# A change to a kernel

A Trainium2 kernel in raw Bass. Each change is traced through the code before it is run; then its result is given, and at the end why.

## The inputs

From the reference program:

~~~python
D_MODEL = 1024
BATCH = 1
SEQ = 1024
DEPTH = 2
DEC_BATCH = 8
DEC_SEQ = 16
PAST_LEN = 512
CHUNK = 64
N_A_LAYERS = DEPTH // 2
N_B_LAYERS = DEPTH - N_A_LAYERS
A_HEADS = 8
A_DQK = D_MODEL // 16
A_DV = D_MODEL // A_HEADS
A_QK_WIDTH = A_HEADS * A_DQK
A_V_WIDTH = A_HEADS * A_DV
A_IN_WIDTH = 2 * A_QK_WIDTH + 2 * A_V_WIDTH + 2 * A_HEADS
GATE_CAP = 15.0
B_HEADS = 16
B_HD = D_MODEL // B_HEADS
Q_BLOCK = 128
KVF_WIDTH = 2 * D_MODEL + B_HEADS
D_FF = ((8 * D_MODEL // 3 + 255) // 256) * 256
EPS = 1e-6
kernel_name = "yoco_mlstm_fox_stream_step"
_drawn_inputs = setup_inputs
def setup_inputs(seed: int = 0) -> dict:
    key = jax.random.key(seed)
    ks = jax.random.split(key, 24)
    f32 = jnp.float32
    def nrm(k, shape, scale=1.0):
        return scale * jax.random.normal(k, shape, f32)
    def w(k, shape, fan_in):
        return jax.random.normal(k, shape, f32) * fan_in ** -0.5
    def gain(k, shape):
        return 1.0 + 0.05 * jax.random.normal(k, shape, f32)
    return dict(
        x_prompt=nrm(ks[0], (BATCH, SEQ, D_MODEL)),
        x_sample=nrm(ks[1], (DEC_BATCH, DEC_SEQ, D_MODEL)),
        cache_k=nrm(ks[2], (DEC_BATCH, PAST_LEN, B_HEADS, B_HD)),
        cache_v=nrm(ks[3], (DEC_BATCH, PAST_LEN, B_HEADS, B_HD)),
        cache_logf=jax.nn.log_sigmoid(jax.random.uniform(ks[4], (DEC_BATCH, PAST_LEN, B_HEADS), f32, 1.0, 4.0)),
        state_c=nrm(ks[5], (DEC_BATCH, N_A_LAYERS, A_HEADS, A_DV, A_DQK), 0.3),
        state_n=nrm(ks[6], (DEC_BATCH, N_A_LAYERS, A_HEADS, A_DQK), 0.3),
        state_m=jax.random.uniform(ks[7], (DEC_BATCH, N_A_LAYERS, A_HEADS), f32, -1.0, 1.0),
        g_mix=gain(ks[8], (DEPTH, D_MODEL)),
        g_ffn=gain(ks[9], (DEPTH, D_MODEL)),
        w_in_a=w(ks[10], (N_A_LAYERS, D_MODEL, A_IN_WIDTH), D_MODEL),
        b_i_a=nrm(ks[11], (N_A_LAYERS, A_HEADS), 0.1),
        b_f_a=jax.random.uniform(ks[12], (N_A_LAYERS, A_HEADS), f32, 3.0, 6.0),
        g_head_a=gain(ks[13], (N_A_LAYERS, A_V_WIDTH)),
        w_out_a=w(ks[14], (N_A_LAYERS, A_V_WIDTH, D_MODEL), A_V_WIDTH),
        g_kv=gain(ks[15], (D_MODEL,)),
        w_kvf=w(ks[16], (D_MODEL, KVF_WIDTH), D_MODEL),
        b_f_b=jax.random.uniform(ks[17], (B_HEADS,), f32, 1.0, 4.0),
        g_k=gain(ks[18], (B_HD,)),
        w_qg_b=w(ks[19], (N_B_LAYERS, D_MODEL, 2 * D_MODEL), D_MODEL),
        g_q_b=gain(ks[20], (N_B_LAYERS, B_HD)),
        w_o_b=w(ks[21], (N_B_LAYERS, D_MODEL, D_MODEL), D_MODEL),
        w_gu=w(ks[22], (DEPTH, D_MODEL, 2 * D_FF), D_MODEL),
        w_down=w(ks[23], (DEPTH, D_FF, D_MODEL), D_FF),
    )
def setup_inputs(seed=0):
    import zlib
    import numpy as np
    out = dict(_drawn_inputs(seed))
    spreads = {}
    factors = {'cache_logf': 4.176, 'g_q_b': 8.0}
    for name, (base, spread) in spreads.items():
        noise = np.random.default_rng([zlib.crc32(name.encode()), seed]).standard_normal(out[name].shape)
        drawn = base * np.exp(spread * noise) if base else spread * noise
        out[name] = __import__('jax').numpy.asarray(drawn.astype(out[name].dtype))
    for name, factor in factors.items():
        out[name] = (out[name] * factor).astype(out[name].dtype)
    return out
~~~

## The kernel

This version passes the check below. Parts that the changes do not touch are left out, as marked.

~~~python
import concourse.bass as bass
from concourse import mybir
from contextlib import ExitStack, contextmanager
fp32 = mybir.dt.float32
fp32r = mybir.dt.float32r
ACT = mybir.ActivationFunctionType
ALU = mybir.AluOpType
AX = mybir.AxisListType
P = 128
D = 1024
SEQ = 1024
DEC_BATCH, DEC_SEQ, PAST = 8, 16, 512
T_ALL = SEQ + DEC_BATCH * DEC_SEQ
NT = T_ALL // P
NP = SEQ // P
# ... lines 16 to 20 left out
B_H, B_HD = 16, 64
B_PAIRS = B_H // 2
# ... lines 23 to 647 left out
def log_sigmoid_act(act, u, w, ready_exp, exp_done, ready_ln, ln_done):
    act.wait_ge(*ready_exp)
    act.activation(u, u, ACT.Exp, scale=-1.0).then_inc(exp_done, 1)
    act.wait_ge(*ready_ln)
    act.activation(w[1], w[0], ACT.Ln).then_inc(ln_done, 1)
def log_sigmoid_dve(dve, c, z, u, w, lw, abs_done, exp_done, sum_done, ln_done):
    dve.scalar_tensor_tensor(u, z, -1.0, z, ALU.mult, ALU.max).then_inc(abs_done, 1)
    dve.wait_ge(exp_done, 1)
# ... lines 656 to 664 left out
def mlstm_gates(nc, g, gates_d, b_i, b_f, state_m, m_prompt, m_sample):
    NG = NP + DEC_BATCH
    with Scope(nc, "mgates") as s:
# ... lines 668 to 674 left out
        chain_sem, scaled, tanh_done, abs_done, exp_done, sum_done, ln_done = (s.sem(n) for n in (
# ... lines 676 to 684 left out
        with nc.Block() as block:
# ... lines 686 to 720 left out
            def _(act):
# ... lines 722 to 724 left out
                log_sigmoid_act(act, u[:, :], (w[:, :], lw[:, :]), (abs_done, 1), exp_done, (sum_done, 1), ln_done)
# ... lines 726 to 730 left out
            def _(dve):
# ... lines 732 to 738 left out
                log_sigmoid_dve(dve, c, lf[:, :], u[:, :], w[:, :], lw[:, :], abs_done, exp_done, sum_done, ln_done)
# ... lines 740 to 782 left out
def mlstm(nc, g, qkvo, h_d, running, c_out, n_out, state_c=None, state_n=None):
# ... lines 784 to 787 left out
    with Scope(nc, tag) as s:
# ... lines 789 to 797 left out
        names = ("ones", "tok_done", "qg_done", "k8_done", "wsv_done", "turned", "t_copied", "bias_ready",
                 "arg_done", "exp_done", "score_ready", "st_done", "num_ready", "num_done",
                 "state_ready", "state_done", "h_done", "stored", "chain", "rounded")
        (ones, tok_done, qg_done, k8_done, wsv_done, turned, t_copied, bias_ready,
         arg_done, exp_done, score_ready, st_done, num_ready, num_done,
# ... lines 803 to 832 left out
        def exists(i):
            return not isinstance(i, int) or 0 <= i < N_C
        def ahead(i, slot, j, n):
            return (i, slot, j + n) if j + n < A_PAIRS else (i + 1, 1 - slot, j + n - A_PAIRS)
        def loads(i, slot):
            return (i - slot) * 8 + 16 if SLOTS == 2 else 16
        with nc.Block() as block:
# ... lines 840 to 894 left out
            def _(pe):
# ... lines 896 to 981 left out
                def chunk(i, slot):
                    for j in range(A_PAIRS):
                        if j and exists(i + 1):
                            turn(i + 1, 1 - slot, j - 1)
                        ni, nslot, nj = ahead(i, slot, j, 2)
                        if exists(ni):
                            bias(ni, nslot, nj)
                        ni, nslot, nj = ahead(i, slot, j, 1)
                        if exists(ni):
                            scores(ni, nslot, nj)
# ... lines 992 to 1021 left out
            def _(act):
# ... lines 1023 to 1028 left out
                def exponent(i, j):
                    act.wait_ge(arg_done, i * A_PAIRS + j + 1)
                    act.activation(arg[:, j], arg[:, j], ACT.Exp).then_inc(exp_done, 1)
# ... lines 1032 to 1045 left out
                def chunk(i, slot):
                    for j in range(A_PAIRS):
                        u = i * A_PAIRS + j
                        if j and exists(i + 1):
                            copy_turned(i + 1, 1 - slot, j - 1)
                        ni, _, nj = ahead(i, slot, j, 2)
                        if exists(ni):
                            exponent(ni, nj)
# ... lines 1054 to 1061 left out
                        if j == A_PAIRS - 1 and exists(i - 1):
# ... lines 1063 to 1079 left out
            def _(dve):
# ... lines 1081 to 1100 left out
                def weighted_scores(i, slot, j):
                    u = i * A_PAIRS + j
                    dve.wait_ge(exp_done, u + 1)
# ... lines 1104 to 1115 left out
                def chunk(i, slot):
                    for j in range(A_PAIRS):
                        u = i * A_PAIRS + j
                        if j == 1:
                            if exists(i - 1):
                                finish(i - 1, 1 - slot)
                            if exists(i + 1):
                                token_factors(i + 1, 1 - slot)
                        ni, nslot, nj = ahead(i, slot, j, 2)
                        if exists(ni):
                            argument(ni, nslot, nj)
                        ni, nslot, nj = ahead(i, slot, j, 1)
                        if exists(ni):
                            weighted_scores(ni, nslot, nj)
# ... lines 1130 to 1164 left out
def fox_gates(nc, g, gates_d, b_f, cache_logf, logf_prompt, logf_sample, ncp_d, ncd_d):
    with Scope(nc, "fgates") as s:
# ... lines 1167 to 1170 left out
        loaded, filled, made, own_made, abs_done, exp_done, sum_done, ln_done, lf_done, out_turned, out_copied, turned, copied, cum_done, stored, chain_sem, wide_made = (
            s.sem(n) for n in ("loaded", "filled", "made", "own_made", "abs", "exp", "sum", "ln", "lf_done", "out_turned", "out_copied",
                               "turned", "copied", "cum_done", "stored", "chain", "wide"))
        banks = [s.ps(f"turn{i}", [P, CB]) for i in range(2)]
        outp = s.ps("outp", [P, NT, B_H])
        with nc.Block() as block:
            @block.sync
            def _(sp):
                sp.dma_start(lf[:, :], gates_d).then_inc(loaded, 16)
                sp.dma_start(bias[:, :], b_f.rearrange("(h o) -> h o", o=1)).then_inc(loaded, 16)
                for k in range(DEC_BATCH):
                    sp.dma_start(cached[:, k], cache_logf[k].rearrange("(t p) h -> p t h", p=P)).then_inc(loaded, 16)
                sp.wait_ge(cum_done, 1)
                sp.dma_start(ncp_d, ncp[:, :]).then_inc(stored, 16)
                sp.wait_ge(out_copied, 1)
                sp.dma_start(logf_prompt[0].rearrange("(t p) h -> p t h", p=P), out[:, 0:NP, :]).then_inc(g.late_stored, 16)
                sp.dma_start(logf_sample.rearrange("s t h -> (s t) h"), out[:, NP, :]).then_inc(g.late_stored, 16)
                for k in range(DEC_BATCH):
                    sp.wait_ge(cum_done, 2 + k)
                    sp.dma_start(ncd_d[k], ncd[:, k:k + 1, :].to_broadcast((B_H, DEC_SEQ, DK))).then_inc(g.late_stored, 16)
                sp.wait_ge(stored, 16)
            @block.gpsimd
            def _(pool):
                pool.memset(ones[:, :], 1.0).then_inc(filled, 1)
                pool.memset(g.own[:, :], 1.0).then_inc(filled, 1)
                pool.memset(wide[:, :, :], 0.0).then_inc(filled, 1)
                pool.wait_ge(filled, 3)
                pool.affine_select(out=g.own[:, :], in_=g.own[:, :], compare_op=ALU.is_ge, fill=0.0,
                                   base=0, pattern=[[-DEC_SEQ, DEC_BATCH]], channel_multiplier=1).then_inc(own_made, 1)
                pool.wait_ge(own_made, 1)
                pool.affine_select(out=g.own[:, :], in_=g.own[:, :], compare_op=ALU.is_ge, fill=0.0,
                                   base=DEC_SEQ - 1, pattern=[[DEC_SEQ, DEC_BATCH]], channel_multiplier=-1).then_inc(own_made, 1)
                pool.affine_select(out=wide[:, :, :], in_=wide[:, :, :], compare_op=ALU.is_ge, fill=NEG,
                                   base=0, pattern=[[-DEC_SEQ, DEC_BATCH], [-1, DEC_SEQ]], channel_multiplier=1).then_inc(made, 1)
            @block.scalar
            def _(act):
                log_sigmoid_act(act, u[:, :], (w[:, :], lw[:, :]), (abs_done, 1), exp_done, (sum_done, 1), ln_done)
                for k in range(DEC_BATCH):
                    act.wait_ge(turned, k + 1)
                    act.activation(lall[:, k, 0:PAST], banks[k % 2][0:B_H, :], ACT.Copy).then_inc(copied, 1)
            @block.vector
            def _(dve):
                c = Chain(dve, chain_sem)
                dve.wait_ge(loaded, 16 * (2 + DEC_BATCH))
                c.link(dve.tensor_scalar(lf[:, :], lf[:, :], bias[:, :], None, ALU.add))
                log_sigmoid_dve(dve, c, lf[:, :], u[:, :], w[:, :], lw[:, :], abs_done, exp_done, sum_done, ln_done)
                dve.sem_inc(lf_done, 1)
                dve.wait_ge(filled, 3)
                dve.tensor_tensor_scan(ncp[:, :], ones[:, 0:SEQ], lf[:, 0:SEQ], 0.0, ALU.mult, ALU.subtract).then_inc(cum_done, 1)
                c.link(dve.tensor_copy(lall[:, :, PAST:DK], lf[:, SEQ:T_ALL].rearrange("h (s t) -> h s t", t=DEC_SEQ)))
                for k in range(DEC_BATCH):
                    dve.wait_ge(copied, k + 1)
                    dve.tensor_tensor_scan(ncd[:, k, :], ones[:, 0:DK], lall[:, k, :], 0.0, ALU.mult, ALU.subtract).then_inc(cum_done, 1)
                dve.wait_ge(out_turned, 1)
                dve.tensor_copy(out[:, :, :], outp[:, :, :]).then_inc(out_copied, 1)
                dve.wait_ge(own_made, 2)
                dve.wait_ge(made, 1)
                c.link(dve.tensor_reduce(g.parity[:, :], g.own[:, :].rearrange("p (c e) -> p e c", e=2), axis=AX.X, op=ALU.add))
                c.link(dve.tensor_tensor(wide[:, :, :], wide[:, :, :], spread(g.own[:, :], DEC_SEQ), ALU.mult))
                c.link(dve.tensor_reduce(g.mask_new[:, :], wide[:, :, :].rearrange("p c k -> p k c"), axis=AX.X, op=ALU.add))
            @block.tensor
            def _(pe):
                pe.wait_ge(loaded, 16 * (2 + DEC_BATCH))
                for k in range(DEC_BATCH):
                    if k >= 2:
                        pe.wait_ge(copied, k - 1)
                    for t in range(PAST_T):
                        ins = pe.transpose(banks[k % 2][0:B_H, t * P:(t + 1) * P], cached[:, k, t, :], g.ident[:, :])
                    ins.then_inc(turned, 1)
                pe.wait_ge(lf_done, 1)
                for t in range(NT):
                    ins = pe.transpose(outp[:, t, :], lf[:, t * P:(t + 1) * P], g.ident[0:B_H, 0:B_H])
                ins.then_inc(out_turned, 1)
def fox_prompt(nc, g, q_d, k_prompt, v_prompt, ncp_d, o_d, cache_k):
    UNITS = 2 * NP
    CPP = P
    SLOTS = 2
    AHEAD, PROBS = 2, 4
    kv = k_prompt.rearrange("(t p) d -> p t d", p=P)
    vv = v_prompt.rearrange("(t p) d -> p t d", p=P)
# ... lines 1251 to 1257 stand in the diff
        for u in range(UNITS):
            if with_incoming and FIRST_IN <= u < FIRST_IN + len(IN):
                at, freed_at[0] = at + 1, freed_at[0] + 1
                incoming[u] = (IN[u - FIRST_IN], at, freed_at[0])
                bank = 0
            groups[u] = []
            for a in range(0, u // 2 + 1, 4):
                bank = 1 - bank
                at, freed_at[bank] = at + 1, freed_at[bank] + 1
                groups[u].append((bank, range(a, min(a + 4, u // 2 + 1)), at, freed_at[bank]))
        return groups, incoming, at, freed_at
    every, incoming, PER_PAIR, FREED = layout(True)
    final = layout(False)[0]
    last_in, last_in_freed = incoming[FIRST_IN + len(IN) - 1][1:]
    def groups(j, u):
        return (final if not exists(j + 1) else every)[u]
    def exists(j):
        return not isinstance(j, int) or 0 <= j < B_PAIRS
    def turned_count(j, n):
        return len(IN) + j * PER_PAIR + n
    def freed_count(j, bank, n):
        return (len(IN) if bank == 0 else 0) + j * FREED[bank] + n
    with Scope(nc, "fprompt") as s:
        kq = s.sb("kq", [P, 2, NP, CPP])
        twice = s.sb("twice", [P, 2, NP * 2, 2, B_HD])
        v, ncum = s.sb("v", [P, SLOTS, NP, CPP]), s.sb("ncum", [P, SLOTS, 2, SEQ])
        kk, kl = s.sb("kk", [P, SLOTS, 2, SEQ], fp32r), s.sb("kl", [P, SLOTS, 2, SEQ], fp32r)
        qq = s.sb("qq", [P, SLOTS, 2, SEQ], fp32r)
        ident_r, mask_r = s.sb("ident_r", [P, P], fp32r), s.sb("mask_r", [P, P], fp32r)
        prob, pt = s.sb("prob", [P, PROBS, SEQ]), s.sb("pt", [P, 2, NP, P])
        mx, rs, rinv = s.sb("mx", [P, PROBS]), s.sb("rs", [P, PROBS]), s.sb("rinv", [P, 2])
        o = s.sb("o", [P, SLOTS, NP, CPP])
        (k_loaded, q_loaded, turned, in_high, scores_ready, shifted, max_done, exp_done, pv_ready, o_done, chain_sem, made) = (
            s.sem(n) for n in ("k_loaded", "q_loaded", "turned", "in_high", "scores_ready", "shifted", "max_done",
                               "exp_done", "pv_ready", "o_done", "chain", "made"))
        doubled = s.sem("doubled")
        freed = [s.sem("freed_by_dve"), s.sem("freed_by_act")]
        nc_loaded, v_loaded, stored = ([s.sem(f"{n}{i}") for i in range(SLOTS)] for n in ("nc_loaded", "v_loaded", "stored"))
        settled = s.sem("settled")
        ps = [s.ps(f"scores{e}", [P, SEQ]) for e in range(2)]
        tb = [s.ps(f"turn{i}", [P, 4, P]) for i in range(2)]
        po = [s.ps(f"o_psum{e}", [P, B_HD]) for e in range(2)]
        def pairs(engine, body, chain=None):
            run(engine, B_PAIRS // SLOTS, lambda i: [body(SLOTS * i + slot, slot) for slot in range(SLOTS)],
                chain, peel_last=True, per=SLOTS * UNITS)
        def ahead(j, slot, u):
            return (j, slot, u + AHEAD) if u + AHEAD < UNITS else (j + 1, 1 - slot, u + AHEAD - UNITS)
        def before(j, slot, u):
            return (j, slot, u - 1) if u else (j - 1, 1 - slot, UNITS - 1)
        def copy_probs(engine, copy, bank, j, u):
            for b, tiles, n, _ in groups(j, u):
                if b != bank:
                    continue
                engine.wait_ge(turned, turned_count(j, n))
                if u >= 2 or not below(j, 1):
                    engine.wait_ge(pv_ready, j * UNITS + u - 1)
                copy(pt[:, u % 2, tiles[0]:tiles[-1] + 1, :], tb[bank][:, 0:len(tiles), :]).then_inc(freed[bank], 1)
        with nc.Block() as block:
            @block.sync
            def _(sp):
                def load_kq(j):
                    cols = bass.ds(j * CPP, CPP)
                    sp.dma_start(kq[:, 0], kv[:, :, cols]).then_inc(k_loaded, 16)
                    sp.dma_start(kq[:, 1], qv[:, :, cols]).then_inc(q_loaded, 16)
                def load(j, slot):
                    cols = bass.ds(j * CPP, CPP)
                    if exists(j + 1):
                        wait(sp, doubled, 4 * j + 4)
                        load_kq(j + 1)
                    if not below(j, SLOTS):
                        wait(sp, shifted, (j - 1) * UNITS)
                    for e in range(2):
                        sp.dma_start(ncum[:, slot, e, :], ncp_d[bass.ds(2 * j + e, 1), :].to_broadcast((P, SEQ))).then_inc(nc_loaded[slot], 16)
                    if not below(j, SLOTS):
                        wait(sp, pv_ready, (j - 1) * UNITS)
                    sp.dma_start(v[:, slot], vv[:, :, cols]).then_inc(v_loaded[slot], 16)
                load_kq(0)
                pairs(sp, load)
                for slot in range(SLOTS):
                    sp.wait_ge(v_loaded[slot], 16 * (B_PAIRS // SLOTS))
            @block.gpsimd
            def _(pool):
                def double(j):
                    if not below(j, 1):
                        wait(pool, turned, len(IN) if below(j, 2) else turned_count(j - 2, last_in))
                    for part in range(2):
                        wait(pool, (k_loaded, q_loaded)[part], j * 16 + 16)
                        src = kq[:, part].rearrange("p t (e d) -> p (t e) d", d=B_HD)
                        for r in range(2):
# ... lines 1347 to 1358 stand in the diff
            @block.tensor
            def _(pe):
                def turn_in(j, slot, item, bank_count):
                    part, e, h = item
                    pe.wait_ge(doubled, 4 * j + 2 * part + 2)
                    if bank_count is not None:
                        pe.wait_ge(freed[0], bank_count)
                    for m in range(4):
                        both = twice[:, part, 2 * (4 * h + m) + e].rearrange("p r d -> p (r d)")
                        ins = pe.transpose(tb[0][:, m, :], both, g.ident[:, :])
                    ins.then_inc(turned, 1)
                def scores(j, slot, u):
                    i, e = u // 2, u % 2
                    if u >= 2 or not below(j, 1):
                        pe.wait_ge(shifted, j * UNITS + u - 1)
                    if u == 0:
                        pe.wait_ge(freed[0], len(IN) if below(j, 1) else freed_count(j - 1, 0, last_in_freed))
                    qs, width = slice(i * P, (i + 1) * P), (i + 1) * P
                    for a in range(0, width, CB):
                        b = min(a + CB, width)
                        pe.matmul(ps[e][:, a:b], qq[:, slot, e, qs], kk[:, slot, e, a:b], start=True, stop=False)
                        pe.matmul(ps[e][:, a:b], qq[0:B_HD, slot, e, qs], kl[0:B_HD, slot, e, a:b], start=False, stop=(b < width))
                    pe.matmul(ps[e][:, width - P:width], ident_r[:, :], mask_r[:, :], start=False, stop=True).then_inc(scores_ready, 1)
                def turn(j, u):
                    pe.wait_ge(exp_done, j * UNITS + u + 1)
                    for bank, tiles, n, freed_n in groups(j, u):
                        if freed_n > 1 or bank == 0 or not below(j, 1):
                            pe.wait_ge(freed[bank], freed_count(j, bank, freed_n - 1))
                        for m, t in enumerate(tiles):
                            ins = pe.transpose(tb[bank][:, m, :], prob[:, u % PROBS, t * P:(t + 1) * P], g.ident[:, :])
                        ins.then_inc(turned, 1)
                def weigh(j, slot, u):
                    i, e = u // 2, u % 2
                    for bank, tiles, n, freed_n in groups(j, u):
                        pe.wait_ge(freed[bank], freed_count(j, bank, freed_n))
                    if u >= 2 or not below(j, 1):
                        pe.wait_ge(o_done, j * UNITS + u - 1)
                    if u == 0:
                        pe.wait_ge(v_loaded[slot], (j - slot) * 8 + 16)
                    for t in range(i + 1):
                        ins = pe.matmul(po[e][:, :], pt[:, u % 2, t, :], v[:, slot, t, e * B_HD:(e + 1) * B_HD], start=(t == 0), stop=(t == i))
                    ins.then_inc(pv_ready, 1)
                def pair(j, slot):
                    for u in range(UNITS):
                        if u in incoming and exists(j + 1):
                            item, n, freed_n = incoming[u]
                            turn_in(j + 1, 1 - slot, item, freed_count(j, 0, freed_n - 1))
                        nj, nslot, nu = ahead(j, slot, u)
                        if exists(nj):
                            scores(nj, nslot, nu)
                        turn(j, u)
                        bj, bslot, bu = before(j, slot, u)
                        if exists(bj):
                            weigh(bj, bslot, bu)
                pe.wait_ge(made, 2)
                for n, item in enumerate(IN):
                    turn_in(0, 0, item, n if n else None)
                for u in range(AHEAD):
                    scores(0, 0, u)
                pairs(pe, pair)
                weigh(B_PAIRS - 1, SLOTS - 1, UNITS - 1)
            @block.vector
            def _(dve):
                c = Chain(dve, chain_sem)
                def low_in(j, slot, item, n):
                    part, e, h = item
                    cols = slice(h * CB, (h + 1) * CB)
                    dve.wait_ge(in_high, n)
                    rows, high, low = ((slice(0, B_HD), kk, kl), (slice(B_HD, P), qq, qq))[part]
                    dve.tensor_tensor(low[rows, slot, e, cols], tb[0][rows, :, :].rearrange("p t n -> p (t n)"),
                                      f32(high[rows, slot, e, cols]), ALU.subtract).then_inc(freed[0], 1)
                def shift(j, slot, u):
                    e, width, k = u % 2, (u // 2 + 1) * P, u % PROBS
                    dve.wait_ge(scores_ready, j * UNITS + u + 1)
                    if u == 0:
                        dve.wait_ge(nc_loaded[slot], (j - slot) * 16 + 32)
                    if u >= PROBS or not below(j, 1):
                        fu, fj = (u - PROBS, j) if u >= PROBS else (u - PROBS + UNITS, j - 1)
                        dve.wait_ge(turned, turned_count(fj, groups(fj, fu)[-1][2]))
                    settle(dve, settled)
                    dve.tensor_tensor_reduce(out=prob[:, k, 0:width], in0=ps[e][:, 0:width], in1=ncum[:, slot, e, 0:width], scale=1.0, scalar=-3e38,
                                             op0=ALU.add, op1=ALU.max, accum_out=mx[:, k:k + 1]).then_inc(shifted, 1)
                    dve.wait_ge(shifted, j * UNITS + u + 1)
                    dve.tensor_scalar(mx[:, k:k + 1], mx[:, k:k + 1], -1.0, None, ALU.mult).then_inc(max_done, 1)
                def invert_sum(u):
                    c.mark(dve.reciprocal(rinv[:, u % 2:u % 2 + 1], rs[:, u % PROBS:u % PROBS + 1]))
                def scale_out(j, slot, u):
                    i, e = u // 2, u % 2
                    c.join()
                    dve.wait_ge(pv_ready, j * UNITS + u + 1)
                    if u == 0 and not below(j, SLOTS):
                        dve.wait_ge(stored[slot], (j - slot) * 8)
                    dve.tensor_scalar(o[:, slot, i, e * B_HD:(e + 1) * B_HD], po[e][:, :], rinv[:, e:e + 1], None, ALU.mult).then_inc(o_done, 1)
                def pair(j, slot):
# ... lines 1453 to 1465 stand in the diff
                dve.tensor_copy(mask_r[:, :], g.mask_qk[:, :]).then_inc(made, 1)
                for n, item in enumerate(IN):
                    low_in(0, 0, item, n + 1)
                for u in range(AHEAD):
                    shift(0, 0, u)
                pairs(dve, pair, c)
                invert_sum(UNITS - 1)
                scale_out(B_PAIRS - 1, SLOTS - 1, UNITS - 1)
            @block.scalar
            def _(act):
                def high_in(j, slot, item, count):
                    part, e, h = item
                    act.wait_ge(turned, count)
                    act.activation((kk, qq)[part][:, slot, e, h * CB:(h + 1) * CB], tb[0][:, :, :].rearrange("p t n -> p (t n)"),
                                   ACT.Copy).then_inc(in_high, 1)
                def exponential(j, u):
                    k, width = u % PROBS, (u // 2 + 1) * P
                    act.wait_ge(max_done, j * UNITS + u + 1)
                    if u >= PROBS or not below(j, 1):
                        act.wait_ge(o_done, j * UNITS + u - PROBS + 1)
                    act.activation(prob[:, k, 0:width], prob[:, k, 0:width], ACT.Exp, bias=mx[:, k:k + 1],
                                   accum_out=rs[:, k:k + 1]).then_inc(exp_done, 1)
                def copy(out, in_):
                    return act.activation(out, in_, ACT.Copy)
                def pair(j, slot):
                    for u in range(UNITS):
                        if u in incoming and exists(j + 1):
                            item, n, _ = incoming[u]
                            high_in(j + 1, 1 - slot, item, turned_count(j, n))
                        copy_probs(act, copy, 1, j, u)
                        nj, _, nu = ahead(j, slot, u)
                        if exists(nj):
                            exponential(nj, nu)
                        if below(j, 1) and u == UNITS // 2:
                            act.dma_start(g.run_k[:, :, :], cache_k[0].rearrange("(t p) h d -> p t (h d)", p=P)).then_inc(g.run_k_loaded, 16)
                for n, item in enumerate(IN):
                    high_in(0, 0, item, n + 1)
                for u in range(AHEAD):
                    exponential(0, u)
                pairs(act, pair)
def fox_running(nc, g, q_d, cache_k, cache_v, k_sample, v_sample, ncd_d, half_d, o_d):
    HALVES = 2
    JH = B_PAIRS // HALVES
    NS = DEC_SEQ
    SLOTS = 2
    kc = cache_k.rearrange("s (t p) h d -> s p t (h d)", p=P)
    vc = cache_v.rearrange("s (t p) h d -> s p t (h d)", p=P)
    kn_d, vn_d = k_sample.rearrange("s t h d -> s t (h d)"), v_sample.rearrange("s t h d -> s t (h d)")
    qn_d = q_d[NT - 1].rearrange("(s t) d -> s t d", t=NS)
    with Scope(nc, "frun") as s:
        k, small = g.run_k, s.sb("small", [NS, 2, D])
        v, vn, ncum = s.sb("v", [P, SLOTS, PAST_T, D]), s.sb("vn", [NS, SLOTS, D]), s.sb("ncum", [P, SLOTS, HALVES, DK])
        kt, ktn, qb = s.sb("kt", [P, SLOTS, B_PAIRS, PAST]), s.sb("ktn", [P, B_PAIRS, NS]), s.sb("qb", [P, B_PAIRS, 2 * NS])
        prob, pt, ptn = s.sb("prob", [P, HALVES, DK]), s.sb("pt", [P, HALVES, PAST_T, P]), s.sb("ptn", [NS, HALVES, P])
        mx, rs, rinv, sel = s.sb("mx", [P, 2]), s.sb("rs", [P, 2]), s.sb("rinv", [P, 2]), s.sb("sel", [P, 2, 2])
        o = s.sb("o", [P, HALVES, B_HD])
        names = ("k_loaded", "kn_loaded", "qn_loaded", "turned", "copied", "small_turned", "kn_copied", "qn_copied", "filled", "scores_ready",
                 "shifted", "max_done", "exp_done", "p_turned", "p_copied", "pv_ready", "o_done", "chain", "moved")
        (k_loaded, kn_loaded, qn_loaded, turned, copied, small_turned, kn_copied, qn_copied, filled, scores_ready,
         shifted, max_done, exp_done, p_turned, p_copied, pv_ready, o_done, chain_sem, moved) = (s.sem(n) for n in names)
        v_loaded, vn_loaded, nc_loaded = ([s.sem(f"{n}{i}") for i in range(SLOTS)] for n in ("v_loaded", "vn_loaded", "nc_loaded"))
        stored = [s.sem(f"stored{i}") for i in range(HALVES)]
        settled, pe_settled = s.sem("settled"), s.sem("pe_settled")
        ps = s.ps("scores", [P, 2 * CB])
        tb = [s.ps(f"turn{i}", [P, 4, P]) for i in range(2)]
        tp = [s.ps(f"pturn{i}", [P, 4, P]) for i in range(2)]
        small_p, po = s.ps("small_p", [P, CB]), s.ps("o_psum", [P, P])
        def streams(engine, body, chain=None):
            run(engine, DEC_BATCH // SLOTS, lambda i: [body(SLOTS * i + slot, slot) for slot in range(SLOTS)], chain, peel_last=True)
        def exists(i):
            return not isinstance(i, int) or i < DEC_BATCH
        with nc.Block() as block:
            @block.sync
            def _(sp):
                def load(i2):
                    for slot in range(SLOTS):
                        i = SLOTS * i2 + slot
                        if not below(i, 1):
                            wait(sp, turned, i * B_PAIRS)
                            sp.dma_start(k[:, :, :], kc[i]).then_inc(k_loaded, 16)
                        if not below(i, 1):
                            wait(sp, small_turned, 2 * i)
                        sp.dma_start(small[:, 0], kn_d[i]).then_inc(kn_loaded, 16)
                        sp.dma_start(small[:, 1], qn_d[i]).then_inc(qn_loaded, 16)
                        if not below(i, SLOTS):
                            wait(sp, pv_ready, (i - 1) * HALVES)
                        sp.dma_start(v[:, slot], vc[i]).then_inc(v_loaded[slot], 16)
                        sp.dma_start(vn[:, slot], vn_d[i]).then_inc(vn_loaded[slot], 16)
                        for e in range(HALVES):
                            sp.dma_start(ncum[:, slot, e, :], ncd_d[i, 8 * e:8 * e + 8].rearrange("h q k -> (h q) k")).then_inc(nc_loaded[slot], 16)
# ... lines 1556 to 1575 left out
            def _(pe):
                def turn_k(i, j0):
# ... lines 1578 to 1582 left out
                    for j in range(j0, j0 + JH):
                        if j >= 2 or not below(i, 1):
                            pe.wait_ge(copied, i * B_PAIRS + j - 1)
# ... lines 1586 to 1588 left out
                def turn_small(i, part):
# ... lines 1590 to 1594 left out
                    for j in range(B_PAIRS):
                        ins = pe.transpose(small_p[:, j * NS:(j + 1) * NS], small[:, part, j * P:(j + 1) * P], g.ident[0:NS, 0:NS])
                    ins.then_inc(small_turned, 1)
                def scores(i, slot, e):
                    u = i * HALVES + e
                    if e == 0:
                        pe.wait_ge(copied, i * B_PAIRS + B_PAIRS)
# ... lines 1602 to 1612 left out
                def turn(i, e):
                    u = i * HALVES + e
                    pe.wait_ge(exp_done, u + 1)
# ... lines 1616 to 1635 left out
                def stream(i, slot):
                    more = exists(i + 1)
# ... lines 1638 to 1657 left out
            def _(act):
                def copy_k(i, slot, j0):
                    for j in range(j0, j0 + JH):
                        act.wait_ge(turned, i * B_PAIRS + j + 1)
# ... lines 1662 to 1664 left out
                def copy_new_k(i):
# ... lines 1666 to 1668 left out
                    act.activation(ktn[:, :, :], small_p[:, 0:B_PAIRS * NS].rearrange("p (j n) -> p j n", n=NS), ACT.Copy).then_inc(kn_copied, 1)
                def exponential(i, e):
# ... lines 1671 to 1674 left out
                    act.activation(prob[:, e, :], prob[:, e, :], ACT.Exp, bias=mx[:, e:e + 1], accum_out=rs[:, e:e + 1]).then_inc(exp_done, 1)
                def stream(i, slot):
                    more = exists(i + 1)
# ... lines 1678 to 1690 left out
            def _(dve):
                c = Chain(dve, chain_sem)
                def copy_new_q(i):
                    dve.wait_ge(small_turned, 2 * i + 2)
                    dve.wait_ge(filled, 1)
                    for half in range(2):
                        rows = slice(half * B_HD, (half + 1) * B_HD)
                        ins = dve.tensor_copy(qb[rows, :, half * NS:(half + 1) * NS], small_p[rows, 0:B_PAIRS * NS].rearrange("p (j n) -> p j n", n=NS))
# ... lines 1699 to 1701 left out
                def shift(i, slot, e):
                    u = i * HALVES + e
                    dve.wait_ge(scores_ready, u + 1)
                    dve.wait_ge(nc_loaded[slot], (i - slot) * 16 + 32)
                    if not below(u, HALVES):
                        dve.wait_ge(p_turned, 2 * u - 2)
                    settle(dve, settled)
                    dve.tensor_tensor_reduce(out=prob[:, e, :], in0=ps[:, 0:DK], in1=ncum[:, slot, e, :], scale=1.0, scalar=-3e38,
                                             op0=ALU.add, op1=ALU.max, accum_out=mx[:, e:e + 1]).then_inc(shifted, 1)
                    dve.wait_ge(shifted, u + 1)
                    dve.tensor_scalar(mx[:, e:e + 1], mx[:, e:e + 1], -1.0, None, ALU.mult).then_inc(max_done, 1)
                def copy_probs(i, e):
                    u = i * HALVES + e
                    dve.wait_ge(p_turned, 2 * u + 1)
                    dve.tensor_copy(pt[:, e], tp[0][:, :, :]).then_inc(p_copied, 1)
                    dve.wait_ge(p_turned, 2 * u + 2)
                    dve.tensor_copy(ptn[:, e], tp[1][0:NS, 0, :]).then_inc(p_copied, 1)
# ... lines 1719 to 1727 left out
                def stream(i, slot):
                    shift(i, slot, 0)
                    shift(i, slot, 1)
                    copy_probs(i, 0)
                    copy_probs(i, 1)
                    scale_out(i, 0)
                    if exists(i + 1):
# ... lines 1735 to 1833 left out
~~~

## The check

Each version is built for the chip and then run in the instruction-level simulator with its race detector on. The run must end, and the outputs must be finite and agree with the reference within bounds. A version can fail by a data race, a semaphore race, a deadlock, NaN or inf, wrong values, a read of memory that it has not written, or a refusal by the build. The simulator fills memory that was never written with NaN and refuses most reads of bytes that still belong to an earlier tile.

## Change 1, to the kernel above

~~~diff
--- before.py
+++ after.py
@@ -1251,7 +1251,7 @@
     qv = q_d[0:NP].rearrange("t p d -> p t d")
     ov = o_d[0:NP].rearrange("t p d -> p t d")
     IN = [(part, e, h) for part in range(2) for e in range(2) for h in range(NP // 4)]
-    FIRST_IN = 1
+    FIRST_IN = 6
     def layout(with_incoming):
         at, freed_at, incoming, groups = 0, [0, 0], {}, {}
         bank = 0
@@ -1347,12 +1347,11 @@
                             pool.tensor_tensor(twice[:, part, :, r, :], src, g.one[:, :].rearrange("p (a b) -> p a b", a=1).to_broadcast(src.shape),
                                                ALU.mult).then_inc(doubled, 1)
                 def store(j, slot):
-                    if exists(j + 2):
-                        double(j + 2)
+                    if exists(j + 1):
+                        double(j + 1)
                     wait(pool, o_done, j * UNITS + UNITS)
                     pool.dma_start(ov[:, :, bass.ds(j * CPP, CPP)], o[:, slot]).then_inc(stored[slot], 16)
                 double(0)
-                double(1)
                 pairs(pool, store)
                 for slot in range(SLOTS):
                     pool.wait_ge(stored[slot], 16 * (B_PAIRS // SLOTS))
@@ -1453,13 +1452,13 @@
                     for u in range(UNITS):
                         if u in incoming and exists(j + 1):
                             low_in(j + 1, 1 - slot, incoming[u][0], (j + 1) * len(IN) + u - FIRST_IN + 1)
-                        nj, nslot, nu = ahead(j, slot, u)
-                        if exists(nj):
-                            shift(nj, nslot, nu)
                         bj, bslot, bu = before(j, slot, u)
                         if exists(bj):
                             invert_sum(bu)
                         copy_probs(dve, dve.tensor_copy, 0, j, u)
+                        nj, nslot, nu = ahead(j, slot, u)
+                        if exists(nj):
+                            shift(nj, nslot, nu)
                         if exists(bj):
                             scale_out(bj, bslot, bu)
                 dve.tensor_copy(ident_r[:, :], g.ident[:, :]).then_inc(made, 1)
~~~

### Trace

1. Hunks in order.
   - `FIRST_IN` 1 → 6: moves the 8 incoming transposes to units 6..13; touches `tb[0]`, `turned`, `freed`, `in_high`.
   - Pool `store`: `double(j + 1)` replaces `double(j + 2)` and the up-front `double(1)` goes; touches `twice`, `kq`, `doubled`.
   - DVE `pair`: `shift(u+2)` moves behind `invert_sum(u-1)` and `copy_probs(u)`; touches `rs`, `rinv`, `pt`, `prob`, `mx`, `ps`.

2. Layout. `IN` has 2·2·2 = 8 items, so units 6..13 < 16. Units 0..5 have one group each, in banks 1,0,1,0,1,0. Units 6 and 7 have an incoming item on bank 0, then a group in bank 1. Units 8..13 have an incoming item, then groups in banks 1 and 0; units 14 and 15 use banks 1 and 0. Counts come from the same `layout`, and `low_in` uses `u - FIRST_IN + 1`, giving 1..8 past `(j + 1) * len(IN)`. Does the next pair's `scores(j+1, 0)` come too early? PE issues it at u=14, after the last `turn_in` at u=13, and it waits `freed_count(j - 1, 0, last_in_freed)`. DVE's `low_in` at u=13 has no need of it. Closed.

3. `twice` and `kq`. At j=0, `double(1)` waits `turned` ≥ 8, so the pair 0 inputs have been read. At j=3, `double(4)` waits `turned_count(2, last_in)`, the last read of pair 3's input. At j=6, `double(7)` waits `turned_count(5, last_in)`; at j=7 nothing is doubled. `kq` is overwritten only after `wait(sp, doubled, 4 * j + 4)`, four increments per `double`. Closed by those waits.

4. Can Pool and SP lock? For pair 1, SP waits `doubled` ≥ 4 from `double(0)` and loads; `double(1)` then gives 8, and PE at u=6 of pair 0 needs 6 or 8. For pair 4, Pool reaches `double(4)` after `o_done` ≥ 48, met by DVE's `scale_out` of pair 2's unit 15 at u=0 of pair 3, before PE needs it at u=6. No cycle.

5. Can DVE lock with `copy_probs` first? PE runs `scores(u+2)`, `turn(u)`, `weigh(u-1)`. `scores(u+2)` needs `shifted` ≥ u+1, met by `shift(u)` two trips before. `turn(u)` needs `exp_done` u+1, which rests on that same shift and on `o_done` u-3. So `copy_probs(u)` can finish before `shift(u+2)`. `scale_out(u-1)` needs `weigh(u-1)`, whose `o_done` bound is u-2. No cycle.

6. Who orders `invert_sum`'s read? It runs `dve.reciprocal(rinv[...], rs[:, u % PROBS...])`, and ACT writes that column through `accum_out=rs[:, k:k + 1]).then_inc(exp_done, 1)`. No DVE line printed here waits on `exp_done`, so the order must be transitive. Before the change, `shift(u+2)` came first and waited `scores_ready` u+3. PE issues those scores after `turn(u-1)`, which waits `exp_done` ≥ u. For unit 0 this was `shift(3)`, with `scores(3)` behind `turn(0)`.

7. Does something else now order it? Middle trip u=5: the previous trip ended with `scale_out(3)`, waiting `pv_ready` 4 from `weigh(3)`. PE issued that after `turn(4)`, which waited `exp_done` ≥ 5. The Trainium skill's TensorE page says matmuls start and complete in program order, so `rs` of unit 4 is covered. At pair starts with j ≥ 1, `scale_out` of the previous trip also exists. Closed for these trips.

8. First trips, j=0. At u=0 `before` gives j=-1, so there is no `invert_sum` and no `scale_out`. Unit 0's only group is bank 1, so DVE's `copy_probs(..., 0, ...)` does nothing. `shift(2)` waits `scores_ready` ≥ 3; `scores(2)` is issued before `turn(0)` and needs only `shifted` ≥ 1. At u=1 there is no `low_in`, since units start at 6, and `invert_sum(0)` follows at once. It reads `rs[:, 0]`. The chain seen by DVE holds `in_high` 1..8, `scores_ready` 1..3, `nc_loaded[0]` and its own `shifted`; ACT issues all eight `high_in` before `exponential(0, 0)`. None implies `exp_done` ≥ 1. `settle` and `Chain.mark` are left out, but the calls name only `settled` and `chain_sem`, and `Chain` is built on DVE; no printed ACT line signals either.

9. The remaining reuse: `shift(u+2)` overwrites `prob` and `mx` slots of unit u-2 behind `turned` for that unit's last group. `pt[:, u % 2]` is guarded by `pv_ready` u-1. Both close.

10. Ranking: the forecast is a data race on `rs[:, 0]`, ACT's exponential write against DVE's reciprocal in pair 0, trip 1. The missing order is certain. An early read would meet unwritten bytes, but `shift(1)` and `shift(2)` give ACT time, so the race detector is the likely first reporter. The Pool and layout changes hold.

Verdict before the run: it fails with a data race (chance of passing: 7 in 100).

### Result

The version failed with a data race.

~~~text
RaceCondition: Single-core race (core 0)
READ(fprompt_rs) without proper synchronization with prior op WRITE(fprompt_rs) which is Activation instruction #798, but this READ is only synchronized with Activation instructions through #797.
Prior Instruction I-15708 : ACT Activation wait:S[fprompt_max_done]>=1 out=[dt.float32@fprompt_prob_set:[[4096, 128], [1, 128]], dt.float32@fprompt_rs_set:[[4, 128], [1, 1]]] in=[dt.float32@fprompt_prob_set:[[4096, 128], [1, 128]], dt.float32@fprompt_mx_set:[[4, 128], [1, 1]], 1, 0] func=ActivationFunctionType.Exp  update:S[fprompt_exp_done]++1
Current Instruction I-14186 : DVE Reciprocal out=[dt.float32@fprompt_rinv_set:[[2, 128], [1, 1]]] in=[dt.float32@fprompt_rs_set:[[4, 128], [1, 1]]]  update:S[fprompt_chain]++1
~~~

## Trying a fix

Step 8 found this: at j=0, u=1, `invert_sum(0)` reads `rs[:, 0]` with no wait that implies `exp_done` 1. The message's I-14186 is that DVE Reciprocal, and I-15708 is ACT's unit 0 exponential, which waits `max_done` 1 and raises `exp_done`. A direct wait is missing.

~~~diff
--- before.py
+++ after.py
@@ -1455,4 +1455,5 @@
                         bj, bslot, bu = before(j, slot, u)
                         if exists(bj):
+                            dve.wait_ge(exp_done, j * UNITS + u)
                             invert_sum(bu)
                         copy_probs(dve, dve.tensor_copy, 0, j, u)
~~~

Unit `bu` is number `j * UNITS + u - 1`, so its exponential brings `exp_done` to exactly `j * UNITS + u`, across pair starts too. ACT issued it at least one trip earlier, and it needs only an older `shift` and `o_done` four units back, so no cycle forms. The closing `invert_sum(UNITS - 1)` stays ordered by `scale_out` of unit 14, behind `turn` of unit 15. The remaining risk is a second fault hidden in the moved loads or in left-out helpers. Chance of passing: 88 in 100.

The patched version passed the check.

The run confirms that with `dve.wait_ge(exp_done, j * UNITS + u)` no race and no second fault is left in the simulator; the patched version was not run on a chip. The patch cures the fault and keeps all three parts of the change. Its wait adds order only at `j=0`, `u=1`; on other trips `scale_out` already implies it. The same wait could stand inside `invert_sum`, given `j`. No hunk was run alone.

## Why change 1 failed

The deciding rule, from the Trainium skill's architecture page, is that engines run independently and synchronise only through semaphores. Before the change, `shift(3)` stood ahead of the first reciprocal and waited `scores_ready` ≥ 4; PE issues `scores(3)` only after `turn(0)`, which waits `exp_done` ≥ 1.

A chip could be harmed too: nothing makes ACT finish first, and an early read would give unit 0 a wrong `rinv`. How often that would happen is not run.

The trace in hindsight. The deciding step is 8, with steps 6 and 7, and all three hold on a recount. Step 8 leaned on the left-out `settle` and `Chain`; the message and the pass after one added wait agree that they gave no order here. Step 10's view that `shift(1)` and `shift(2)` give ACT time was a guess about timing. The patched version keeps the `FIRST_IN` and Pool changes, which supports steps 2 to 5 in the simulator.

To carry over. When a consumer is moved ahead of a block on its own engine, list what that block's waits implied about other engines, and recheck every trip, the first above all, where the previous trip's waits do not exist.
